# A change to a kernel

A Trainium2 kernel in raw Bass. Each change is traced through the code before it is run; then its result is given, and at the end why.

## The inputs

From the reference program:

~~~python
D_MODEL = 2048
BATCH = 1
SEQ = 256
DEPTH = 1
N_MIXERS = 2
N_HEADS = 16
HEAD_DIM = 128
N_KV_GROUPS = 4
HEADS_PER_GROUP = N_HEADS // N_KV_GROUPS
CMP_BLOCK = 32
CMP_STRIDE = 16
CMP_HIDDEN = 2 * HEAD_DIM
SEL_BLOCK = 64
SEL_TOPK = 16
WINDOW = 512
Q_BLOCK = 128
N_GATES = 3
KV_WIDTH = N_KV_GROUPS * HEAD_DIM
NSA_IN_COLS = N_HEADS * HEAD_DIM + 6 * KV_WIDTH + N_GATES * N_HEADS
REL_BUCKETS = 32
REL_MAX_DIST = 128
SSM_GROUP = 16
SSM_GROUPS = D_MODEL // SSM_GROUP
SSM_STATE = 64
D_FF = ((8 * D_MODEL + 2) // 3 + 255) // 256 * 256
N_NSA_LAYERS = (DEPTH + N_MIXERS - 1) // N_MIXERS
N_S5_LAYERS = DEPTH // N_MIXERS
RMS_EPS = 1e-6
NEG_INF = -1e30
FORCE_SCORE = 1e9
CHUNK = 64
MLSTM_HEADS = 8
MLSTM_WIDTH = D_MODEL
MLSTM_HEAD_DIM = MLSTM_WIDTH // MLSTM_HEADS
QK_CONV_WIDTH = 4
POOL_GROUPS = 4
POOL_WIDTH = D_MODEL // 2
POOL_GROUP_DIM = POOL_WIDTH // POOL_GROUPS
POOL_WINDOWS = (2, 4, 8, 16)
_drawn_inputs = setup_inputs
def setup_inputs(seed=0):
    out = dict(first_inputs(seed))
    for name, value in second_inputs(seed + 1).items():
        if name != "x":
            out[name + "_2"] = value
    return out
def setup_inputs(seed=0):
    import zlib
    import numpy as np
    out = dict(_drawn_inputs(seed))
    spreads = {}
    factors = {'mix_norm_g': 3.259,
     'cmp_pos_k': 7.917,
     'mlstm_i_bias_2': 64.0,
     'qk_conv_b_2': 8.0,
     'mlstm_norm_w_2': 3.088,
     'ffn_norm_g': 4.253,
     'cmp_pos_v': 2.715}
    for name, (base, spread) in spreads.items():
        noise = np.random.default_rng([zlib.crc32(name.encode()), seed]).standard_normal(out[name].shape)
        drawn = base * np.exp(spread * noise) if base else spread * noise
        out[name] = jnp.asarray(drawn.astype(out[name].dtype))
    for name, factor in factors.items():
        out[name] = (out[name] * factor).astype(out[name].dtype)
    return out
~~~

## The kernel

This version passes the check below. Parts that the changes do not touch are left out, as marked.

~~~python
import math
from contextlib import ExitStack, contextmanager
import numpy as np
import concourse.bass as bass
from concourse import mybir
F32 = mybir.dt.float32
F32R = mybir.dt.float32r
ACT = mybir.ActivationFunctionType
ALU = mybir.AluOpType
P = 128
S = 256
D = 2048
TT = S // P
KT = D // P
HEADS, GROUPS, DH = 16, 4, 128
HPG = HEADS // GROUPS
CB, CS = 32, 16
NC = (S - CB) // CS + 1
BUCKETS, MAX_DIST = 32, 128
FF = 5632
FKT = FF // P
CH = 2 * DH
MH, MD = 8, 256
# ... lines 24 to 27 left out
BLK, FT = 512, 4
HB, HT = BLK // 2, FT // 2
CC = 1024
NB = KT // 2
ND = FKT // 2
RING = 4
AHEAD = 3
NUP = FF // BLK
NML = 6 * NB
NMG = 3 * NB + NB // 2
# ... lines 38 to 40 left out
C_Q = C_VC + 4 * NB
C_OUT = C_Q + 4 * NB
C_UP = C_OUT + 4 * NB
C_DOWN = C_UP + 2 * NUP * NB
C_ML = C_DOWN + 4 * ND
C_MG = C_ML + 1 + 4 * NML
C_WO = C_MG + 4 * NMG
CHUNKS = C_WO + 4 * NB
# ... lines 49 to 61 stand in the diff
TRI = P + S
KC = 16
# ... lines 64 to 69 left out
MIX, FFN, FINAL, PRE = range(4)
WARM_UP = 14
ATT_SLOTS = 12
def real(gi, n):
    return n < HPG and (not isinstance(gi, int) or gi * HPG + n >= 0)
class Pos:
    def __init__(self, base, i=0, n=0):
        if isinstance(i, int):
            base, i, n = base + i * n, 0, 0
        assert n % RING == 0
        self.base, self.i, self.n = base, i, n
    def at(self, j):
        return self.base + j if self.n == 0 else self.i * self.n + (self.base + j)
    def slot(self, j):
        return (self.base + j) % RING
    def lap(self, j):
        lap = (self.base + j) // RING
        return lap if self.n == 0 else self.i * (self.n // RING) + lap
    def exists(self, j):
        return self.n != 0 or self.base + j < CHUNKS
    def after_first_lap(self, j):
        return self.n != 0 or self.base + j >= RING
class Chain:
    def __init__(self, engine, done):
        self.engine, self.done, self.start, self.k, self.i, self.per = engine, done, 0, 0, 0, 0
    def link(self, instruction):
        self.k += 1
        instruction.then_inc(self.done, 1)
        base = self.start + self.k
        self.engine.wait_ge(self.done, base if isinstance(self.i, int) else self.i * self.per + base)
# ... lines 100 to 108 left out
def program(nc, d):
    ctx = ExitStack()
    def sb(name, shape, dt=F32, scope=ctx):
        return scope.enter_context(nc.sbuf_tensor(name, shape, dt))
    def sem(name):
        return ctx.enter_context(nc.semaphore(name))
    raw = [sb(f"raw{n}", [P, CC]) for n in range(RING)]
    w_hl = [sb(f"w_hl{n}", [P, 2, CC], F32R) for n in range(RING)]
    x_hl = sb("x_hl", [P, KT, 2, S], F32R)
    h = sb("h", [P, KT, S])
    ident = sb("ident", [P, P])
    ones = sb("ones", [P, P])
    gains = sb("gains", [P, 4, KT])
    gain2 = sb("gain2", [P, KT])
    stat = sb("stat", [P, 2, S])
    sq = sb("sq", [P, FT, S])
    cross = sb("cross", [P, HT, S])
    rms = sb("rms", [P, 4, S + TT])
    rtmp = sb("rtmp", [P, S + TT])
# ... lines 128 to 152 left out
            o_hl = sb("o_hl", [P, HEADS, 2, S], F32R, scope=s1c)
# ... lines 154 to 165 left out
        f_hl = sb("f_hl", [P, FKT, 2, S], F32R, scope=s2)
        f_a = sb("f_a", [P, TT, BLK], scope=s2)
        f_b = sb("f_b", [P, TT, BLK], scope=s2)
        f_squares = f_a[:, :, :].rearrange("p t c -> p (t c)").rearrange("p (f s) -> p f s", f=FT)
    with ExitStack() as s3:
# ... lines 171 to 198 left out
        with ExitStack() as s3b:
            m_hl = sb("m_hl", [P, KT, 2, S], F32R, scope=s3b)
            m_a = sb("m_a", [P, TT, BLK], scope=s3b)
            m_b = sb("m_b", [P, TT, BLK], scope=s3b)
# ... lines 203 to 209 stand in the diff
        post_var = sb("post_var", [P, TT], scope=s4)
        post = sb("post", [P, TT], scope=s4)
# ... lines 212 to 215 left out
    sets = [ctx.enter_context(nc.psum_tensor(f"set{n}", [P, 2 * BLK], F32)) for n in range(2)]
    m_01 = ctx.enter_context(nc.psum_tensor("misc01", [P, 2 * BLK], F32))
# ... lines 218 to 220 left out
    hi_ready, lo_ready = sem("hi_ready"), sem("lo_ready")
    chunks_done = sem("chunks_done")
    taken = sem("taken")
# ... lines 224 to 229 left out
    xh_ready, x_ready = sem("xh_ready"), sem("x_ready")
    sq_ready, stats_ready, stats_sum = sem("sq_ready"), sem("stats_ready"), sem("stats_sum")
    var_ready, rms_ready = sem("var_ready"), sem("rms_ready")
# ... lines 233 to 239 left out
    pt_done, pt_ready, o_done, o_ready = sem("pt_done"), sem("pt_ready"), sem("o_done"), sem("o_ready")
    up_sig, ft_done, fh_ready, f_ready = sem("up_sig"), sem("ft_done"), sem("fh_ready"), sem("f_ready")
# ... lines 242 to 252 left out
    mn_var, mn_root, o_sig, zg_sig = sem("mn_var"), sem("mn_root"), sem("o_sig"), sem("zg_sig")
    yat_done = sem("yat_done")
    ya_made, yah_ready, ya_ready = sem("ya_made"), sem("yah_ready"), sem("ya_ready")
# ... lines 256 to 262 stand in the diff
    x_sq = [sq[:, :, :], q_t[:, :, :]] + [k_flat[:, n * FT * S:(n + 1) * FT * S].rearrange("p (a s) -> p a s", s=S) for n in range(2)]
    def sums(unit):
        both = sets[unit % 2][:, :].rearrange("p (f m s) -> p f m s", f=HT, m=2)
        return both[:, :, 0, :], both[:, :, 1, :]
    def row(n):
        return rms[:, n, 0:S]
    def rows(n, count=FT):
        return row(n).unsqueeze(1).to_broadcast([P, count, S])
    def col(n, t):
        return rms[:, n, S + t:S + t + 1]
    def flat(ap):
        return ap.rearrange("p a b -> p (a b)")
    def parts(at, j):
        w, whole = w_hl[at.slot(j)], raw[at.slot(j)][:, :]
        if at.n == 0 and at.at(j) in NARROW:
# ... lines 278 to 283 stand in the diff
    def up_set(b):
        return sets[(B_UP + b) % 2][:, :].rearrange("p (t c) -> p t c", t=TT)
# ... lines 286 to 288 left out
    def piece(tile, t, q):
        return tile[:, t, q * BLK:(q + 1) * BLK]
    def ml_block(i, b):
        if isinstance(i, int) and i == 0 and b == 0:
            return Pos(C_ML), B_ML
        return Pos(C_ML + 1 + b * NB, i, NML), B_ML + 1 + i * ML_PART + ML_UNITS[b]
# ... lines 295 to 321 left out
        for t, q, ready, count in ((0, 0, y_ready, 1), (0, 1, y_ready, 2), (0, 2, y2_ready, 1), (0, 3, y2_ready, 2),
                                   (1, 0, y_ready, 3), (1, 1, y_ready, 4), (1, 2, y2_ready, 3), (1, 3, y_ready, 5)):
# ... lines 324 to 327 left out
    def _(pool):
        own = Chain(pool, pool_own)
        g = nc.gpsimd
        for dst, name in ((rel[0:BUCKETS, :], "rel"), (ohd[:, :], "ohd")):
# ... lines 332 to 337 left out
        for dst, name in ((w2[:, :, :, :], "w2"), (pos[:, :, :], "pos"), (valid[:, :], "valid")):
# ... lines 339 to 349 left out
        def load_bias(gi):
            pool.dma_start(bias_g[:, :, :], bias[:, bass.ds(gi * HPG, HPG), :]).then_inc(bg_in, 16)
        def group(gi, first=False, last_group=False):
            for n in range(HPG):
# ... lines 354 to 364 left out
                for b, t, lo, w in ((1, 0, O_SEL, P), (1, 1, O_SEL + P, S), (2, 0, O_WIN, P), (2, 1, O_WIN + P, S)):
                    last = g.tensor_tensor(pr[:, lo:lo + w], pr[:, lo:lo + w],
# ... lines 367 to 372 stand in the diff
        group(0, first=True)
# ... lines 374 to 377 left out
        for dst, name in ((sel, "sel"), (causal, "causal"), (tri, "tri"), (g_bias[:, :], "g_bias"), (head_gain[:, :], "head_gain")):
            pool.dma_start(dst, d[name]).then_inc(decay_in, 16)
# ... lines 380 to 382 left out
        with pool.Fori(1, 4) as i:
            pool.wait_ge(cur_free, i)
# ... lines 385 to 394 stand in the diff
        a = nc.scalar.activation
        def split(at, j):
            if not at.exists(j):
                return
            act.wait_ge(raw_ready[at.slot(j)], (at.lap(j) + 1) * 16)
# ... lines 400 to 402 left out
            a(high, whole, ACT.Copy).then_inc(hi_ready, 1)
        def take_cross(done, unit, src, dst):
            act.wait_ge(chunks_done, done)
            if not isinstance(unit, int) or unit > 0:
                act.wait_ge(taken, unit)
            a(dst, src, ACT.Copy).then_inc(crossed, 1)
        def splits(at, count, extras=None, unit=None, the_set=0):
            for j in range(count):
                split(at, j + AHEAD)
                if unit is not None and j == count // 2:
                    take_cross(at.at(j), unit, sums(the_set)[1], cross[:, :, :])
                if extras and j in extras:
# ... lines 415 to 423 stand in the diff
        def square(dst, src, free, scale=1.0):
            if free is not None:
                act.wait_ge(stats_ready, free)
            return a(dst, src, ACT.Square, scale=scale)
        act.dma_start(gains[:, :, :], d["gains"]).then_inc(gains_in, 16)
# ... lines 429 to 480 left out
        def take_pt(gi, n):
# ... lines 482 to 488 left out
            a(prob_t[:, 1, :], m[3][:, 0:TRI], ACT.Copy).then_inc(pt_ready, 1)
# ... lines 490 to 499 left out
        def attentions(gi, slots=NB):
            return {s: lambda s=s: attention(gi, s) for s in range(slots)}
        splits(Pos(C_Q), NB, {0: lambda: hidden_gelu(1)}, B_Q, B_Q)
        splits(Pos(C_Q + NB), NB, attentions(0), B_Q + 2, B_Q)
# ... lines 504 to 525 stand in the diff
                act.wait_ge(rms_ready, 2)
# ... lines 527 to 529 left out
            splits(Pos(C_UP + NB, i, 2 * NB), NB)
# ... lines 531 to 548 stand in the diff
            last.then_inc(done, 1)
# ... lines 550 to 553 left out
        def ya_high(i):
            act.wait_ge(yat_done, i + 1)
            for f in range(FT):
                kt = i * FT + f
# ... lines 558 to 564 stand in the diff
                act.wait_ge(first_normed, 1)
            else:
                act.wait_ge(taken, ml_block(i, 0)[1] + 2)
# ... lines 568 to 575 left out
            def yb_high():
                act.wait_ge(yb_made, i + 1)
                a(yb_hl[:, bass.ds(i * 2, 2), 0, :], t2[:, 2:4, :], ACT.Copy).then_inc(ybh_ready, 1)
# ... lines 579 to 619 left out
        def merged_high(i):
            act.wait_ge(mgt_done, i + 1)
            a(m_hl[:, bass.ds(i * FT, FT), 0, :], by_features, ACT.Copy).then_inc(mh2_ready, 1)
# ... lines 623 to 632 left out
            splits(Pos(C_MG + 3 * NB, i, NMG), NB // 2)
# ... lines 634 to 644 stand in the diff
            elif t == 0:
# ... lines 646 to 652 left out
        def scale_out(t, q):
            a(piece(y_t, t, q), piece(y_t, t, q), ACT.Copy, scale=post[:, t:t + 1]).then_inc(y_scaled, 1)
        def post_root(t):
            act.wait_ge(post_var_ready, t + 1)
# ... lines 657 to 664 stand in the diff
        post_root(0)
# ... lines 666 to 675 left out
    def _(dve):
        own = Chain(dve, dve_own)
        v = nc.vector
        tt, stt = v.tensor_tensor, v.scalar_tensor_tensor
        def split(at, j):
# ... lines 681 to 684 left out
            tt(low, whole, high.bitcast(F32), ALU.subtract).then_inc(lo_ready, 1)
        def splits(at, count, extras=None, urgent=None, half=None):
            for j in range(count):
                if urgent and j in urgent:
                    urgent[j]()
                split(at, j + AHEAD)
                if half and j == count // 2:
                    dve.wait_ge(chunks_done, at.at(count // 2))
                    half()
                if extras and j in extras:
                    extras[j]()
            dve.wait_ge(chunks_done, at.at(count))
        def psum(number):
            return sets[number % 2][:, :].rearrange("p (f s) -> p f s", f=FT)
        def summed(dst, unit, the_set, no_cross):
            dve.wait_ge(crossed, unit + (1 - no_cross))
# ... lines 701 to 710 stand in the diff
            own.link(v.tensor_scalar(rtmp[:, 0:width], m[bank][:, 0:width], 1.0 / D, EPS, ALU.mult, ALU.add))
            v.reciprocal(rtmp[:, 0:width], rtmp[:, 0:width]).then_inc(var_ready, 1)
# ... lines 713 to 723 left out
        tt(w_hl[0][:, 1, BLK:], raw[0][:, BLK:], w_hl[0][:, 0, BLK:].bitcast(F32), ALU.subtract).then_inc(lo_ready, 1)
# ... lines 725 to 731 left out
        def add_squares(src, k, count, first):
            dve.wait_ge(sq_ready, count)
            own.link(tt(src[:, 0:2, :], src[:, 0:2, :], src[:, 2:4, :], ALU.add))
            if first:
                last = tt(stat[:, k, :], src[:, 0, :], src[:, 1, :], ALU.add)
            else:
                own.link(tt(src[:, 0, :], src[:, 0, :], src[:, 1, :], ALU.add))
                last = tt(stat[:, k, :], stat[:, k, :], src[:, 0, :], ALU.add)
            last.then_inc(stats_ready, 1)
        def take(unit, the_set, no_cross, dst, norm, scale=None):
# ... lines 742 to 746 left out
        def take_block(at, unit, the_set, no_cross, dst, norm, scale=None, free=None, **steps):
# ... lines 748 to 754 left out
        def take_tokens(number, dsts, norm, width=BLK):
# ... lines 756 to 901 left out
        def take_head(gi, n):
# ... lines 903 to 905 left out
            src = m[1][:, 0:S].rearrange(halves, t=TT)[:, :, ::-1]
# ... lines 907 to 909 left out
            tt(low, src, high.bitcast(F32), ALU.subtract).then_inc(o_ready, 1)
        def heads_out(gi, slots=NB):
            return {2 * n: lambda n=n: take_head(gi, n - 3) for n in range((slots + 1) // 2) if real(gi, n - 3)}
# ... lines 913 to 919 left out
        def softmaxes(gi, slots=NB):
            return {2 * n + 1: lambda n=n: softmax_step(gi, n) for n in range(slots // 2)}
        q_scale = DH ** -0.5
        take_block(Pos(C_Q), B_Q, B_Q, NO_CROSS_Q, q_t[:, :, ::-1], MIX, q_scale, extras={3: hidden, 6: compressed})
        take_block(Pos(C_Q + NB), B_Q + 2, B_Q, NO_CROSS_Q, q_t[:, :, ::-1], MIX, q_scale,
                   extras=heads_out(0), urgent=softmaxes(0))
# ... lines 926 to 961 stand in the diff
                dve.wait_ge(up_sig, i + 1)
# ... lines 963 to 966 left out
            dve.wait_ge(taken, i * 2 + (B_UP + 1))
            for t in range(TT):
                last = stt(f_b[:, t, :], up_set(1)[:, t, :], col(FFN, t), f_a[:, t, :], ALU.mult, ALU.mult)
            last.then_inc(taken, 1)
# ... lines 971 to 990 stand in the diff
            dve.wait_ge(zg_sig, i + 1)
            dve.wait_ge(o_sig, i + 1)
# ... lines 993 to 995 left out
        def ya_product(i):
            dve.wait_ge(taken, ml_block(i, 5)[1] + 1)
# ... lines 998 to 1006 left out
        def mlstm(i, first):
            at, number = ml_block(i, 0)
# ... lines 1009 to 1015 stand in the diff
                dve.wait_ge(rms_ready, 4)
                own.link(tt(rms[:, PRE, :], rms[:, PRE, :], rms[:, FINAL, :], ALU.mult))
                tt(t1[:, :, :], t1[:, :, :], rows(PRE), ALU.mult).then_inc(first_normed, 1)
                splits(Pos(C_ML + NB), 1)
                dve.wait_ge(crossed, B_ML + 3 - NO_CROSS_ML)
                own.link(tt(g_fm[:, :], sets[(B_ML + 2) % 2][0:2 * MH, 0:S], cross[0:2 * MH, 0, :], ALU.add))
                tt(g_fm[:, :], sets[(B_ML + 2) % 2][0:2 * MH, S:2 * S], g_fm[:, :], ALU.add).then_inc(taken, 1)
                dve.wait_ge(taken, B_ML + 3)
                tt(g_fm[:, :], g_fm[:, :], rms[0:2 * MH, PRE, 0:S], ALU.mult).then_inc(gates_normed, 1)
            else:
                splits(at, NB, {0: lambda: z_silu_tokens(i - 1), 1: lambda: ya_product(i - 1), 4: lambda: ya_low(i - 1)},
                       half=lambda: take(number, the_set, no_cross, t1[:, 0:2, :], PRE))
# ... lines 1028 to 1167 left out
        def merged_low(i):
            dve.wait_ge(mh2_ready, i + 1)
            kts = bass.ds(i * FT, FT)
            tt(m_hl[:, kts, 1, :], by_features, m_hl[:, kts, 0, :].bitcast(F32), ALU.subtract).then_inc(m_ready, 1)
        def merge(i, first):
# ... lines 1173 to 1182 left out
            tt(m_t[:, :, :], m_t[:, :, :], m_b[:, :, :], ALU.add).then_inc(mg_made, 1)
# ... lines 1184 to 1194 stand in the diff
               ALU.mult).then_inc(out_taken, 1)
# ... lines 1196 to 1201 left out
        def post_variance(t):
            dve.wait_ge(out_squared, 7 + t)
            own.link(stt(post_var[:, t:t + 1], post_sq[:, t, 3:4], 1.0 / D, post_part[:, t:t + 1], ALU.mult, ALU.add))
# ... lines 1205 to 1216 stand in the diff
        splits(last_block, NB - RING, takes_out(2) | {3: first_squares})
        for j in range(NB - RING, NB - AHEAD):
# ... lines 1219 to 1225 stand in the diff
        post_variance(1)
        dve.wait_ge(chunks_done, CHUNKS)
        take_out(3, 1)
        dve.wait_ge(post_ready, 2)
# ... lines 1230 to 1237 stand in the diff
        def await_set(number):
            if isinstance(number, int):
                if number > 1:
# ... lines 1241 to 1258 stand in the diff
            for k, kt in enumerate(kts):
                for t in range(TT):
                    o = out[:, t * BLK:(t + 1) * BLK]
                    c = slice(k * BLK, (k + 1) * BLK)
                    x = slice(t * P, (t + 1) * P)
                    mm(o, hl[:, kt, 0, x], w[:, 0, c], start=first and k == 0, stop=False, skip_group_check=True)
                    mm(o, hl[:, kt, 0, x], w[:, 1, c], start=False, stop=False, skip_group_check=True)
                    last = mm(o, hl[:, kt, 1, x], w[:, 0, c], start=False, stop=True, skip_group_check=True)
            return last
# ... lines 1268 to 1303 left out
        def unit(at, j0, number, the_set, n, ready, hl, emit, steps, first_wait=None):
# ... lines 1305 to 1314 left out
        def gemm_tokens(at, the_set, n=NB, ready=None, hl=x_hl, steps=None):
            for j in range(n):
                kts = (2 * j, 2 * j + 1)
                chunk(at, j, ready(kts[1]) if ready else None, lambda: block_tokens(at, j, sets[the_set % 2], hl, kts, j == 0))
                if steps and j in steps:
                    steps[j]()
        def gemm(at, number, the_set, n=NB, ready=None, hl=x_hl, emit=(unit_features, unit_features), steps=None,
                 first_wait=None):
            for half in range(2):
                unit(at, half * (n // 2), number + half, the_set + half, n // 2, ready if half == 0 else None, hl,
                     emit[half], steps, first_wait if half == 0 else None)
# ... lines 1326 to 1341 left out
        def stats(k, bank, count):
            pe.wait_ge(stats_ready, count)
            mm(m[bank][:, 0:S], ones[:, :], stat[:, k, :], start=True, stop=True)
            for t in range(TT):
                last = mm(m[bank][:, S + t:S + t + 1], stat[:, k, t * P:(t + 1) * P], ones[:, 0:1], start=True, stop=True)
            last.then_inc(stats_sum, 1)
# ... lines 1348 to 1462 left out
        def attentions(gi, slots=NB):
            return {s: lambda s=s: attention(gi, s) for s in range(slots)}
        gemm(Pos(C_Q), B_Q, B_Q, steps={2: hidden, 5: compressed}, first_wait=(taken, B_VC + 1))
# ... lines 1466 to 1470 left out
        await_set(B_OUT)
        at, slot = Pos(C_OUT), 0
        for block_no, j0, count in ((0, 0, 6), (1, 0, 6), (0, 6, 2), (1, 6, 2)):
            for j in range(j0, j0 + count):
                kts = (2 * j, 2 * j + 1)
# ... lines 1476 to 1513 stand in the diff
            pe.wait_ge(mpt_ready, i * 2 + 2)
            pe.wait_ge(yb_made, i + 1)
            back_by_features(hn, yat_done)
# ... lines 1517 to 1526 stand in the diff
            def gate_inputs():
# ... lines 1528 to 1604 left out
        def merged_by_features(i):
            pe.wait_ge(mg_made, i + 1)
            if not (isinstance(i, int) and i == 0):
                pe.wait_ge(m_ready, i)
            back_by_features(m_t, mgt_done)
        def merge(i, first):
            for b, (n, hl, ready) in enumerate((
                    (NB, x_hl, None), (NB, x_hl, None), (NB, ya_hl, lambda kt: (ya_ready, kt // FT + 1)),
                    (NB // 2, yb_hl, lambda kt: (yb_ready, kt // 2 + 1)))):
                if first and b == 0:
                    pe.wait_ge(o_sig, 4)
# ... lines 1616 to 1619 left out
                steps = None
                if b == 0:
                    steps = {2: lambda: ya_by_features(3)} if first else {1: lambda: merged_by_features(i - 1)}
                gemm_tokens(Pos(C_MG + b * NB, i, NMG), B_MG + b, n, ready, hl, steps)
# ... lines 1624 to 1640 stand in the diff
            else:
# ... lines 1642 to 1644 left out
            for j in range(NB if n < 3 else NB - RING):
                kts = (2 * j, 2 * j + 1)
                wait = (m_ready, kts[1] // FT + 1) if n == 0 else None
# ... lines 1648 to 1655 stand in the diff
        last.then_inc(half_out, 1)
# ... lines 1657 to 1687 left out
def blocks(w):
    k, n = w.shape
    return w.reshape(k // (2 * P), 2, P, n // BLK, BLK).transpose(3, 0, 2, 1, 4).reshape(n // BLK, k // (2 * P), P, CC)
def halves(w):
    k, n = w.shape
    return w.reshape(k // (4 * P), 4, P, n // BLK, 2, HB).transpose(3, 4, 0, 2, 1, 5).reshape(n // BLK, k // (2 * P), P, CC)
def lay_out(a):
# ... lines 1695 to 1700 left out
    first = halves(part[0])[0].reshape(2, NB // 2, P, CC).transpose(1, 0, 2, 3).reshape(NB, P, CC)
    stream = [first] + [halves(part[n])[0] for n in (1, 2, 4)]
# ... lines 1703 to 1706 left out
    stream.append(gate_chunk(w_in[:, kvw + 6 * k_width:]))
    for n, name in ((3, "cmp_w1_k"), (5, "cmp_w1_v")):
# ... lines 1709 to 1721 stand in the diff
    for name, width in (("q", D), ("k", D), ("v", D), ("o", D), ("z", D), ("gates", 2 * MH), ("u", len(POOLS) * PG),
                        ("zb", len(POOLS) * PG), ("ga", D), ("gb", D)):
# ... lines 1724 to 1739 left out
    cur = np.concatenate([
        conv.transpose(2, 4, 1, 3, 0).reshape(4, P, 2 * FT * 5),
        a["pool_scale_2"][0].reshape(4, 2, P).transpose(0, 2, 1),
        a["pool_w_2"][0].reshape(4, 2, P, PG).transpose(0, 2, 1, 3).reshape(4, P, 2 * PG),
        head,
# ... lines 1745 to 1754 stand in the diff
        "g_bias": np.broadcast_to(np.concatenate([a["mlstm_i_bias_2"][0], a["mlstm_f_bias_2"][0]]), (P, 2 * MH)),
# ... lines 1756 to 1769 left out
~~~

## The check

Each version is built for the chip and then run in the instruction-level simulator with its race detector on. The run must end, and the outputs must be finite and agree with the reference within bounds. A version can fail by a data race, a semaphore race, a deadlock, NaN or inf, wrong values, a read of memory that it has not written, or a refusal by the build. The simulator fills memory that was never written with NaN and refuses most reads of bytes that still belong to an earlier tile.

## Change 1, to the kernel above

~~~diff
--- before.py
+++ after.py
@@ -49,13 +49,13 @@
 NARROW = (C_G1, C_ML + NB)
 B_KV, B_G1, B_VC, B_Q = 0, 8, 9, 13
 B_OUT = B_Q + 2 * GROUPS
-B_UP = B_OUT + 6
+B_UP = B_OUT + 4
 B_DOWN = B_UP + 2 * NUP
-B_ML = B_DOWN + 8
+B_ML = B_DOWN + 4
 ML_UNITS, ML_PART = (0, 2, 4, 6, 7, 8), 9
 B_MG = B_ML + 1 + 4 * ML_PART
 B_WO = B_MG + 4 * 2
-NO_CROSS_Q, NO_CROSS_ML = 2, 16 + 2 * NUP
+NO_CROSS_Q, NO_CROSS_ML = 2, 10 + 2 * NUP
 LOW = 64
 PART, PARTS, HALF_ROWS = 16, 3, 64
 STACK = HALF_ROWS + PARTS * PART
@@ -203,7 +203,7 @@
             m_t = sb("m_t", [P, TT, BLK], scope=s3b)
     with ExitStack() as s4:
         y_t = sb("y_t", [P, TT, D], scope=s4)
-        h_t = sb("h_t", [P, TT, 2, BLK], scope=s4)
+        gain_row = sb("gain_row", [P, D], scope=s4)
         post_row = sb("post_row", [P, D], scope=s4)
         post_sq = sb("post_sq", [P, TT, 4], scope=s4)
         post_part = sb("post_part", [P, TT], scope=s4)
@@ -256,7 +256,8 @@
     ga_sig, gb_sig, mg_made, mgt_done, mh2_ready, m_ready = (
         sem("ga_sig"), sem("gb_sig"), sem("mg_made"), sem("mgt_done"), sem("mh2_ready"), sem("m_ready"))
     post_in, half_out, out_taken, out_squared = sem("post_in"), sem("half_out"), sem("out_taken"), sem("out_squared")
-    first_out_ready, ht_done, ht_taken = sem("first_out_ready"), sem("ht_done"), sem("ht_taken")
+    first_out_ready, rows_copied = sem("first_out_ready"), sem("rows_copied")
+    rows_in, hf_done = sem("rows_in"), sem("hf_done")
     post_var_ready, post_ready, y_scaled = sem("post_var_ready"), sem("post_ready"), sem("y_scaled")
     y_ready, y2_ready, y_out = sem("y_ready"), sem("y2_ready"), sem("y_out")
     k_flat = k_all[:, :, :].rearrange("p g k -> p (g k)")
@@ -278,6 +279,9 @@
             both = w[:, :, :].rearrange("p a c -> p (a c)").rearrange("p (k a c) -> p k a c", k=KT, a=2)
             return both[:, :, 0, :], both[:, :, 1, :], whole.rearrange("p (k c) -> p k c", k=KT)
         return w[:, 0, :], w[:, 1, :], whole
+    h_rows = h[:, :, :].rearrange("p k s -> p (k s)").rearrange("p (t d) -> p t d", t=TT)
+    def row_block(n):
+        return h_rows[:, :, n * BLK:(n + 1) * BLK]
     by_features = m_01[:, :].rearrange("p (f s) -> p f s", f=FT)
     def merge_set(b):
         return sets[(B_MG + b) % 2]
@@ -367,6 +371,9 @@
                                            sh[:, b, t:t + 1].to_broadcast([P, w]), ALU.mult)
                 last.then_inc(probs_ready, 1)
         pool.wait_ge(taken, B_Q)
+        pool.wait_ge(x_ready, KT)
+        pool.wait_ge(sq_ready, 4)
+        pool.dma_start(h_rows, d["x_rows"]).then_inc(rows_in, 16)
         pool.wait_ge(kvc_ready, 1)
         load_bias(0)
         g.memset(prob_ct[:, :].bitcast(F32), 0.0)
@@ -385,10 +392,11 @@
             g.tensor_copy(dec[:, :, :], decay[:, bass.ds(i * 2, 2), :]).then_inc(dec_ready, 1)
             pool.dma_start(cur[:, :], d["cur"][i]).then_inc(cur_in, 16)
         pool.wait_ge(chunks_done, C_WO)
-        pool.dma_start(post_row[:, :], bass.AP(tensor=d["post"].tensor, offset=0, ap=[[0, P], [1, D]])).then_inc(post_in, 16)
+        for dst, name in ((gain_row, "final"), (post_row, "post")):
+            pool.dma_start(dst[:, :], bass.AP(tensor=d[name].tensor, offset=0, ap=[[0, P], [1, D]])).then_inc(post_in, 16)
         for n, (t, q) in enumerate(((0, 2), (0, 3), (1, 2))):
             pool.wait_ge(y_scaled, n + 1)
-            g.tensor_tensor(piece(y_t, t, q), piece(y_t, t, q), h_t[:, t, q - 2, :], ALU.add).then_inc(y2_ready, 1)
+            g.tensor_tensor(piece(y_t, t, q), piece(y_t, t, q), piece(h_rows, t, q), ALU.add).then_inc(y2_ready, 1)
     @block.scalar
     def _(act):
         own = Chain(act, act_own)
@@ -415,9 +423,13 @@
                     extras[j]()
             if unit is not None:
                 take_cross(at.at(count), unit + 1, sums(the_set + 1)[1], cross[:, :, :])
-        def operand(kt, n):
+        def operand(kt, n, src=None):
             gain = gain2[:, kt] if n is None else gains[:, n, kt]
-            a(x_hl[:, kt, 0, :], h[:, kt, :], ACT.Copy, scale=gain).then_inc(xh_ready, 1)
+            a(x_hl[:, kt, 0, :], h[:, kt, :] if src is None else src, ACT.Copy, scale=gain).then_inc(xh_ready, 1)
+        def block_operand(n, gain, count):
+            act.wait_ge(hf_done, count)
+            for f in range(FT):
+                operand(bass.ds(n * FT + f, 1), gain, by_features[:, f:f + 1, :])
         def root(n, count):
             act.wait_ge(var_ready, count)
             a(rms[:, n, :], rtmp[:, :], ACT.Sqrt).then_inc(rms_ready, 1)
@@ -504,22 +516,20 @@
         with act.Fori(1, GROUPS - 1) as gi:
             splits(Pos(C_Q + NB, gi, NB), NB, attentions(gi), gi * 2 + (B_Q + 2), B_Q)
         def out_operand(n):
-            for f in range(FT):
-                act.wait_ge(taken, n * 2 + B_OUT if n else B_OUT + 1)
-                operand(bass.ds(n * FT + f, 1), FFN)
+            block_operand(n, FFN, n + 1)
         def out_square(n):
-            square(sq[:, :, :], h[:, bass.ds(n * FT, FT), :], n + 1).then_inc(sq_ready, 1)
-        splits(Pos(C_OUT), 2 * NB, attentions(3, ATT_SLOTS + 1) | {15: lambda: out_operand(0)})
-        splits(Pos(C_OUT + 2 * NB), NB, {0: lambda: out_square(0), 1: lambda: out_operand(1), 4: lambda: out_square(1)})
-        splits(Pos(C_OUT + 3 * NB), NB, {1: lambda: out_operand(2), 3: lambda: out_square(2)})
-        out_operand(3)
-        out_square(3)
+            square(sq[:, :, :], by_features, n + 1).then_inc(sq_ready, 1)
+        splits(Pos(C_OUT), 2 * NB, attentions(3, ATT_SLOTS + 1))
+        splits(Pos(C_OUT + 2 * NB), NB, {0: lambda: out_operand(0), 1: lambda: out_square(0), 3: lambda: out_operand(1),
+                                         4: lambda: out_square(1)})
+        splits(Pos(C_OUT + 3 * NB), NB, {2: lambda: out_operand(2), 3: lambda: out_square(2)})
         def up_high(i):
             act.wait_ge(ft_done, i + 1)
             a(f_hl[:, bass.ds(i * FT, FT), 0, :], by_features, ACT.Copy).then_inc(fh_ready, 1)
         def up(i, first):
             at = Pos(C_UP, i, 2 * NB)
-            splits(at, NB, {5: lambda: root(FFN, 2)} if first else {2: lambda: up_high(i - 1)})
+            splits(at, NB, {2: lambda: out_operand(3), 3: lambda: out_square(3), 6: lambda: root(FFN, 2)} if first else
+                   {2: lambda: up_high(i - 1)})
             act.wait_ge(chunks_done, at.at(NB))
             act.wait_ge(taken, i * 2 + B_UP)
             if first:
@@ -531,18 +541,17 @@
         up(0, True)
         with act.Fori(1, NUP) as i:
             up(i, False)
-        for i in range(2):
-            for b in range(2):
-                splits(Pos(C_DOWN + b * ND, i, 2 * ND), ND, {2: lambda: up_high(NUP - 1)} if i == b == 0 else None)
-                act.wait_ge(taken, i * 4 + (B_DOWN + 2 * b + 2))
-                for f in range(FT):
-                    operand(bass.ds(i * (2 * FT) + (b * FT + f), 1), None)
-                free = i * 4 + (5 + 2 * b)
-                square(sq[:, :, :], h[:, bass.ds(i * (2 * FT) + b * FT, FT), :], free).then_inc(sq_ready, 1)
-                for f in range(FT):
-                    kt = bass.ds(i * (2 * FT) + (b * FT + f), 1)
-                    last = square(f_squares[:, f, :], h[:, kt, :], None, gains[:, FINAL, kt])
-                last.then_inc(sq_ready, 1)
+        def down_operand(n):
+            block_operand(n, None, 4 + n + 1)
+        def down_squares(n):
+            square(sq[:, :, :], by_features, 5 + 2 * n).then_inc(sq_ready, 1)
+            for f in range(FT):
+                kt = n * FT + f
+                last = square(f_squares[:, f, :], by_features[:, f, :], None, gains[:, FINAL, kt:kt + 1])
+            last.then_inc(sq_ready, 1)
+        for n in range(4):
+            splits(Pos(C_DOWN + n * ND), ND, {2: lambda: up_high(NUP - 1)} if n == 0 else
+                   {2: lambda n=n: down_operand(n - 1), 3: lambda n=n: down_squares(n - 1)})
         def token_sigmoid(i, b, dst, done):
             for t in range(TT):
                 last = a(dst[:, t, :], by_tokens(i, b)[:, t, :], ACT.Sigmoid, scale=col(PRE, t))
@@ -558,7 +567,7 @@
                 last = a(ya_hl[:, kt, 0, :], by_features[:, f, :], ACT.Copy, scale=head_gain[:, kt:kt + 1])
             last.then_inc(yah_ready, 1)
         def mlstm(i, first):
-            splits(ml_block(i, 0)[0], NB, {6: lambda: root(FINAL, 3)} if first else
+            splits(ml_block(i, 0)[0], NB, {1: lambda: down_operand(3), 2: lambda: down_squares(3), 6: lambda: root(FINAL, 3)} if first else
                    {0: lambda: zg_sigmoid(i - 1), 3: lambda: ya_high(i - 1)}, ml_block(i, 0)[1], ml_set(i, 0))
             if first:
                 root(PRE, 4)
@@ -634,11 +643,9 @@
         merge(0, True)
         with act.Fori(1, 4) as i:
             merge(i, False)
-        def take_rows(n):
-            act.wait_ge(ht_done, n + 1)
-            for t in range(TT):
-                last = a(h_t[:, t, n, :], m[2 * t + n][:, :], ACT.Copy)
-            last.then_inc(ht_taken, 1)
+        def copy_rows(t, q):
+            act.wait_ge(first_out_ready, t * 2 + q + 1)
+            a(m[2 * t + q][:, :], piece(h_rows, t, q), ACT.Copy).then_inc(rows_copied, 1)
         def square_out(n, t):
             if n < 3:
                 act.wait_ge(chunks_done, C_WO + (n + 1) * NB)
@@ -657,8 +664,8 @@
             a(post[:, t:t + 1], post_var[:, t:t + 1], ACT.Sqrt).then_inc(post_ready, 1)
         def squares_out(n):
             return {t: lambda t=t: square_out(n, t) for t in range(TT)}
-        splits(Pos(C_WO), NB, {2: lambda: merged_high(3), 5: lambda: take_rows(0), 7: lambda: take_rows(1)})
-        splits(Pos(C_WO + NB), NB, squares_out(0))
+        splits(Pos(C_WO), NB, {2: lambda: merged_high(3)})
+        splits(Pos(C_WO + NB), NB, squares_out(0) | {3 + 2 * t + q: lambda t=t, q=q: copy_rows(t, q) for t in range(TT) for q in range(2)})
         splits(Pos(C_WO + 2 * NB), NB, squares_out(1))
         splits(Pos(C_WO + 3 * NB), NB, squares_out(2) | {2: lambda: a(stat[:, 0, 0:1], ones[:, 0:1], ACT.Sqrt)})
         square_out(3, 0)
@@ -701,10 +708,10 @@
             return tt(dst, sums(the_set)[0], cross[:, :, :], ALU.add)
         def halves(dst):
             return [dst[:, h * HT:(h + 1) * HT, :] for h in range(2)]
-        def operand(kt, n, count):
+        def operand(kt, n, count, src=None):
             gain = gain2[:, kt] if n is None else gains[:, n, kt]
             dve.wait_ge(xh_ready, count)
-            stt(x_hl[:, kt, 1, :], h[:, kt, :], gain, x_hl[:, kt, 0, :].bitcast(F32),
+            stt(x_hl[:, kt, 1, :], h[:, kt, :] if src is None else src, gain, x_hl[:, kt, 0, :].bitcast(F32),
                 ALU.mult, ALU.subtract).then_inc(x_ready, 1)
         def variance(count, bank=0, width=S + TT):
             dve.wait_ge(stats_sum, count)
@@ -926,36 +933,35 @@
         with own.loop(1, GROUPS - 1, 5 * HPG + 2) as gi:
             take_block(Pos(C_Q + NB, gi, NB), gi * 2 + (B_Q + 2), B_Q, NO_CROSS_Q, q_t[:, :, ::-1], MIX, q_scale,
                        extras=heads_out(gi), urgent=softmaxes(gi))
-        def add_to_h(number, kts):
-            own.link(tt(h[:, kts, :], sums(number)[0], h[:, kts, :], ALU.add))
-            tt(h[:, kts, :], sums(number)[1], h[:, kts, :], ALU.add).then_inc(taken, 1)
-        def out_operands(n, count):
-            dve.wait_ge(taken, count)
+        def add_rows(unit, n):
+            dst = row_block(n)
+            tt(dst, sets[unit % 2][:, :].rearrange("p (t c) -> p t c", t=TT), dst, ALU.add).then_inc(taken, 1)
+        def block_operands(n, gain, count):
             for f in range(FT):
-                operand(bass.ds(n * FT + f, 1), FFN, n * FT + (KT + f + 1))
+                operand(bass.ds(n * FT + f, 1), gain, count + f + 1, by_features[:, f:f + 1, :])
         def out_block(n):
-            kts = bass.ds(n * FT, FT)
-            tt(h[:, kts, :], psum(B_OUT + n), h[:, kts, :], ALU.add).then_inc(taken, 1)
+            add_rows(B_OUT + n, n)
+        def out_operands(n):
+            block_operands(n, FFN, KT + n * FT)
         def first_out():
+            dve.wait_ge(rows_in, 16)
             dve.wait_ge(chunks_done, C_OUT + 14)
             out_block(0)
         def h_squares(n):
             return lambda: add_squares(sq, 0, n + 5, n == 0)
-        splits(Pos(C_OUT), 2 * NB, heads_out(3, ATT_SLOTS + 1) | {14: first_out, 15: lambda: out_operands(0, B_OUT + 1)},
-               softmaxes(3, ATT_SLOTS))
-        for n, extras in ((2, {0: lambda: out_block(1), 1: lambda: out_operands(1, B_OUT + 2), 2: h_squares(0), 5: h_squares(1)}),
-                          (3, {1: lambda: out_operands(2, B_OUT + 4), 5: h_squares(2)})):
-            unit = B_OUT + 2 * n - 2
-            splits(Pos(C_OUT + n * NB), NB, extras,
-                   half=lambda n=n, unit=unit: add_to_h(unit, bass.ds(n * FT, HT)))
-            add_to_h(unit + 1, bass.ds(n * FT + HT, HT))
-        out_operands(3, B_OUT + 6)
+        splits(Pos(C_OUT), 2 * NB, heads_out(3, ATT_SLOTS + 1) | {14: first_out}, softmaxes(3, ATT_SLOTS))
+        out_block(1)
+        splits(Pos(C_OUT + 2 * NB), NB, {1: lambda: out_operands(0), 2: h_squares(0), 4: lambda: out_operands(1), 5: h_squares(1)})
+        out_block(2)
+        splits(Pos(C_OUT + 3 * NB), NB, {3: lambda: out_operands(2), 4: h_squares(2)})
+        out_block(3)
         def up_low(i):
             dve.wait_ge(fh_ready, i + 1)
             kts = bass.ds(i * FT, FT)
             tt(f_hl[:, kts, 1, :], by_features, f_hl[:, kts, 0, :].bitcast(F32), ALU.subtract).then_inc(f_ready, 1)
         def up(i, first):
-            splits(Pos(C_UP, i, 2 * NB), NB, {1: h_squares(3), 4: lambda: variance(2)} if first else {3: lambda: up_low(i - 1)})
+            splits(Pos(C_UP, i, 2 * NB), NB, {3: lambda: out_operands(3), 4: h_squares(3), 5: lambda: variance(2, 2)} if first else
+                   {3: lambda: up_low(i - 1)})
             if first:
                 dve.wait_ge(rms_ready, 2)
             def gated():
@@ -971,20 +977,19 @@
         up(0, True)
         with own.loop(1, NUP, 0) as i:
             up(i, False)
-        def final_squares(j):
-            return {2: lambda: add_squares(sq, 0, 9 + 2 * j, j == 0), 3: lambda: add_squares(f_squares, 1, 10 + 2 * j, j == 0)}
-        for j in range(4):
-            unit = B_DOWN + 2 * j
-            splits(Pos(C_DOWN + j * ND), ND, final_squares(j - 1) if j else {3: lambda: up_low(NUP - 1)},
-                   half=lambda unit=unit, j=j: add_to_h(unit, bass.ds(j * FT, HT)))
-            add_to_h(unit + 1, bass.ds(j * FT + HT, HT))
-            dve.wait_ge(taken, unit + 2)
-            for f in range(FT):
-                operand(bass.ds(j * FT + f, 1), None, 2 * KT + j * FT + f + 1)
+        def down_operands(n):
+            block_operands(n, None, 2 * KT + n * FT)
+        def final_squares(j, first):
+            return {first: lambda: add_squares(sq, 0, 9 + 2 * j, j == 0),
+                    first + 1: lambda: add_squares(f_squares, 1, 10 + 2 * j, j == 0)}
+        for n in range(4):
+            splits(Pos(C_DOWN + n * ND), ND, {3: lambda n=n: down_operands(n - 1)} | final_squares(n - 1, 4) if n else
+                   {3: lambda: up_low(NUP - 1)})
+            add_rows(B_DOWN + n, n)
         def second_variance():
             dve.wait_ge(rms_ready, 3)
             own.link(tt(rtmp[:, :], rms[:, FINAL, :], rms[:, FINAL, :], ALU.mult))
-            own.link(tt(rtmp[:, :], rtmp[:, :], m[1][:, 0:S + TT], ALU.mult))
+            own.link(tt(rtmp[:, :], rtmp[:, :], m[3][:, 0:S + TT], ALU.mult))
             own.link(v.tensor_scalar(rtmp[:, :], rtmp[:, :], 1.0 / D, EPS, ALU.mult, ALU.add))
             v.reciprocal(rtmp[:, :], rtmp[:, :]).then_inc(var_ready, 1)
         def z_silu_tokens(i):
@@ -1009,7 +1014,7 @@
             the_set = ml_set(i, 0)
             no_cross = NO_CROSS_ML + 3 * i
             if first:
-                splits(at, NB, final_squares(3) | {6: lambda: variance(4), 7: second_variance}, half=lambda: summed(
+                splits(at, NB, {2: lambda: down_operands(3)} | final_squares(3, 3) | {6: lambda: variance(4, 2), 7: second_variance}, half=lambda: summed(
                     t1[:, 0:2, :], number, the_set, NO_CROSS_ML).then_inc(taken, 1))
                 summed(t1[:, 2:4, :], number + 1, the_set + 1, NO_CROSS_ML).then_inc(taken, 1)
                 dve.wait_ge(taken, number + 2)
@@ -1184,11 +1189,9 @@
         merge(0, True)
         with own.loop(1, 4, 0) as i:
             merge(i, False)
-        def first_layer_out(j):
-            for kt in (2 * j + KT // 2, 2 * j + KT // 2 + 1):
-                kt %= KT
-                last = stt(h[:, kt, :], h[:, kt, :], gains[:, FINAL, kt:kt + 1], row(FINAL), ALU.mult, ALU.mult)
-            last.then_inc(first_out_ready, 1)
+        def first_layer_out(t, q):
+            stt(piece(h_rows, t, q), piece(h_rows, t, q), col(FINAL, t), gain_row[:, q * BLK:(q + 1) * BLK],
+                ALU.mult, ALU.mult).then_inc(first_out_ready, 1)
         def take_out(n, t):
             dve.wait_ge(out_squared, 2 * n + t + 1)
             tt(piece(y_t, t, n), sets[(B_WO + n) % 2][:, t * BLK:(t + 1) * BLK], post_row[:, n * BLK:(n + 1) * BLK],
@@ -1205,12 +1208,11 @@
             v.reciprocal(post_var[:, t:t + 1], post_var[:, t:t + 1]).then_inc(post_var_ready, 1)
         def finish(t, q, rows):
             stt(piece(y_t, t, q), piece(y_t, t, q), post[:, t:t + 1], rows, ALU.mult, ALU.add).then_inc(y_ready, 1)
-        def first_rows(j):
-            if j == 3:
-                merged_low(3)
-            first_layer_out(j)
-        splits(Pos(C_WO), NB, {j: lambda j=j: first_rows(j) for j in range(NB)})
-        dve.wait_ge(post_in, 16)
+        def first_rows(n):
+            dve.wait_ge(post_in, 32)
+            for t, q in (((0, 0), (0, 1)), ((1, 0), (1, 1)), ((0, 2), (0, 3)), ((1, 2), (1, 3)))[n]:
+                first_layer_out(t, q)
+        splits(Pos(C_WO), NB, {3: lambda: merged_low(3)} | {4 + n: lambda n=n: first_rows(n) for n in range(4)})
         splits(Pos(C_WO + NB), NB, takes_out(0))
         splits(Pos(C_WO + 2 * NB), NB, takes_out(1))
         last_block = Pos(C_WO + 3 * NB)
@@ -1219,7 +1221,7 @@
             split(last_block, j + AHEAD)
         post_variance(0)
         take_out(3, 0)
-        dve.wait_ge(ht_done, 4)
+        dve.wait_ge(rows_copied, 4)
         dve.wait_ge(post_ready, 1)
         finish(0, 0, m[0][:, :])
         finish(0, 1, m[1][:, :])
@@ -1230,8 +1232,8 @@
         dve.wait_ge(out_taken, 2 * 4)
         finish(1, 0, m[2][:, :])
         finish(1, 1, m[3][:, :])
-        dve.wait_ge(ht_taken, 2)
-        finish(1, 3, h_t[:, 1, 1, :])
+        dve.wait_ge(first_out_ready, 8)
+        finish(1, 3, piece(h_rows, 1, 3))
     @block.tensor
     def _(pe):
         mm = nc.tensor.matmul
@@ -1241,18 +1243,6 @@
                     pe.wait_ge(taken, number - 1)
             else:
                 pe.wait_ge(taken, number - 1)
-        def block_features(at, j, out, hl, kts, first):
-            pe.wait_ge(lo_ready, at.at(j) + 1)
-            w = w_hl[at.slot(j)]
-            for k, kt in enumerate(kts):
-                for f in range(FT):
-                    c = slice(k * BLK + f * P, k * BLK + (f + 1) * P)
-                    o = out[:, f * S:(f + 1) * S]
-                    starts = first and k == 0 and f % 2 == 0
-                    mm(o, w[:, 0, c], hl[:, kt, 0, :], start=starts, stop=False, skip_group_check=True)
-                    mm(o, w[:, 0, c], hl[:, kt, 1, :], start=False, stop=False, skip_group_check=True)
-                    last = mm(o, w[:, 1, c], hl[:, kt, 0, :], start=False, stop=True, skip_group_check=True)
-            return last
         def block_tokens(at, j, out, hl, kts, first):
             pe.wait_ge(lo_ready, at.at(j) + 1)
             w = w_hl[at.slot(j)]
@@ -1476,38 +1466,58 @@
                 if (block_no, j) == (1, 0):
                     await_set(B_OUT + 1)
                 chunk(at, slot, heads_ready(kts[1]),
-                      lambda: block_features(at, slot, sets[(B_OUT + block_no) % 2], o_hl, kts, j == 0))
+                      lambda: block_tokens(at, slot, sets[(B_OUT + block_no) % 2], o_hl, kts, j == 0))
                 if slot < ATT_SLOTS:
                     attention(3, slot)
                 slot += 1
-        for n in (2, 3):
-            gemm(Pos(C_OUT, n, NB), B_OUT + 2 * n - 2, B_OUT, hl=o_hl)
         def back_by_features(src, done):
             for f in range(FT):
                 for t in range(TT):
                     last = nc.tensor.transpose(by_features[:, f, t * P:(t + 1) * P], src[:, t, f * P:(f + 1) * P], ident[:, :])
             last.then_inc(done, 1)
+        def rows_by_features(unit, count):
+            pe.wait_ge(taken, unit + 1)
+            return back_by_features(row_block(count % 4), hf_done)
+        def out_by_features(n):
+            if n == 0:
+                pe.wait_ge(o_ready, HEADS)
+            else:
+                pe.wait_ge(x_ready, KT + FT * n)
+                pe.wait_ge(sq_ready, 4 + n)
+            rows_by_features(B_OUT + n, n)
+        out_by_features(0)
+        await_set(B_OUT + 2)
+        gemm_tokens(Pos(C_OUT + 2 * NB), B_OUT + 2, hl=o_hl, steps={2: lambda: out_by_features(1)})
+        await_set(B_OUT + 3)
+        gemm_tokens(Pos(C_OUT + 3 * NB), B_OUT + 3, hl=o_hl, steps={1: lambda: out_by_features(2)})
         def up_by_features(i):
             pe.wait_ge(taken, i * 2 + (B_UP + 2))
             if isinstance(i, int) and i == 0:
-                pe.wait_ge(var_ready, 2)
+                pe.wait_ge(x_ready, 2 * KT)
+                pe.wait_ge(sq_ready, 8)
             else:
                 pe.wait_ge(f_ready, i)
             back_by_features(f_b, ft_done)
         def up(i, first):
             await_set(i * 2 + B_UP)
             gemm_tokens(Pos(C_UP, i, 2 * NB), B_UP, ready=operand_ready(KT) if first else None,
-                        steps={3: lambda: stats(0, 0, 5)} if first else {1: lambda: up_by_features(i - 1)})
+                        steps={1: lambda: out_by_features(3), 4: lambda: stats(0, 2, 5)} if first else {1: lambda: up_by_features(i - 1)})
             await_set(i * 2 + (B_UP + 1))
             gemm_tokens(Pos(C_UP + NB, i, 2 * NB), B_UP + 1)
         up(0, True)
         with pe.Fori(1, NUP) as i:
             up(i, False)
-        for i in range(2):
-            for b in range(2):
-                gemm(Pos(C_DOWN + b * ND, i, 2 * ND), i * 4 + (B_DOWN + 2 * b), B_DOWN, n=ND, hl=f_hl,
-                     ready=(lambda kt: (f_ready, kt // FT + 1)) if b == 0 else None,
-                     steps={1: lambda: up_by_features(NUP - 1)} if i == b == 0 else None)
+        def down_by_features(n):
+            if n == 0:
+                pe.wait_ge(f_ready, NUP)
+            else:
+                pe.wait_ge(x_ready, 2 * KT + FT * n)
+                pe.wait_ge(sq_ready, 8 + 2 * n)
+            rows_by_features(B_DOWN + n, 4 + n)
+        for n in range(4):
+            await_set(B_DOWN + n)
+            gemm_tokens(Pos(C_DOWN + n * ND), B_DOWN + n, ND, (lambda kt: (f_ready, kt // FT + 1)) if n == 0 else None, f_hl,
+                        {1: (lambda: up_by_features(NUP - 1)) if n == 0 else (lambda n=n: down_by_features(n - 1))})
         def ya_by_features(i):
             pe.wait_ge(ya_made, i + 1)
             pe.wait_ge(mp_ready, i * 2 + 2)
@@ -1517,10 +1527,10 @@
         def mlstm(i, first):
             at, number = ml_block(i, 0)
             def norms():
-                stats(0, 0, 13)
-                stats(1, 1, 13)
+                stats(0, 2, 13)
+                stats(1, 3, 13)
             gemm(at, number, ml_set(i, 0), ready=operand_ready(2 * KT) if first else None,
-                 steps={5: norms} if first else {2: lambda: ya_by_features(i - 1)}, first_wait=None if first else (o_sig, i))
+                 steps={0: lambda: down_by_features(3), 5: norms} if first else {2: lambda: ya_by_features(i - 1)}, first_wait=None if first else (o_sig, i))
             if first:
                 await_set(B_ML + 2)
                 narrow(Pos(C_ML + NB), sets[(B_ML + 2) % 2])
@@ -1624,17 +1634,6 @@
         merge(0, True)
         with pe.Fori(1, 4) as i:
             merge(i, False)
-        def rows_by_tokens(n):
-            pe.wait_ge(first_out_ready, 2 * n + 2)
-            if n < 2:
-                pe.wait_ge(m_ready, 4)
-            if n >= 2:
-                pe.wait_ge(ht_taken, n - 1)
-            for t in range(TT):
-                for f in range(FT):
-                    kt = (n * FT + f + KT // 2) % KT
-                    last = nc.tensor.transpose(m[2 * t + n % 2][:, f * P:(f + 1) * P], h[:, kt, t * P:(t + 1) * P], ident[:, :])
-            last.then_inc(ht_done, 1)
         for n in range(4):
             if n < 2:
                 pe.wait_ge(taken, B_WO - 1 + n)
@@ -1648,8 +1647,6 @@
                 chunk(at, j, wait, lambda: block_tokens(at, j, out, m_hl, kts, j == 0))
                 if n * NB + j == 1:
                     merged_by_features(3)
-                if n * NB + j in (4, 6, 8, 10):
-                    rows_by_tokens((n * NB + j - 4) // 2)
         for j in range(NB - RING, NB):
             pe.wait_ge(lo_ready, at.at(j) + 1)
             last = half_tokens(at, j, out, m_hl, (2 * j, 2 * j + 1), 0, j == NB - 1)
@@ -1709,13 +1706,13 @@
         compress = a[name][0].reshape(NB, 4, P, CH).transpose(0, 2, 1, 3).reshape(NB, P, CC)
         stream.append(np.stack([blocks(part[n])[0], compress], axis=1).reshape(2 * NB, P, CC))
     stream += list(halves(w_in[:, :kvw]))
-    o = blocks(a["nsa_w_out"][0][:, :2 * BLK])
-    stream += [o[0][:6], o[1][:6], o[0][6:], o[1][6:], *halves(a["nsa_w_out"][0][:, 2 * BLK:])]
+    o = blocks(a["nsa_w_out"][0])
+    stream += [o[0][:6], o[1][:6], o[0][6:], o[1][6:], o[2], o[3]]
     up = a["ffn_w_in"][0]
     gate_part, value_part = blocks(up[:, :FF]), blocks(up[:, FF:])
     for j in range(NUP):
         stream += [gate_part[j], value_part[j]]
-    stream += list(halves(a["ffn_w_out"][0]))
+    stream += list(blocks(a["ffn_w_out"][0]))
     w2 = a["w_in_2"][0]
     at = 0
     cols = {}
@@ -1745,10 +1742,12 @@
     ], axis=2)
     return {
         "x": a["x"][0].T.reshape(KT, P, S).transpose(1, 0, 2),
+        "x_rows": a["x"][0].reshape(TT, P, D).transpose(1, 0, 2),
         "weights": np.concatenate(stream, axis=0),
         "gains": np.stack([vec(a["mix_norm_g"][0]), vec(a["ffn_norm_g"][0]), vec(a["final_norm_g"]),
                            vec(a["norm_pre_w_2"][0])], axis=1),
         "post": a["norm_post_w_2"][0].reshape(1, D),
+        "final": a["final_norm_g"].reshape(1, D),
         "rel": a["rel_bias"],
         "w2": np.stack([a["cmp_w2_k"][0].reshape(2, P, DH), a["cmp_w2_v"][0].reshape(2, P, DH)]).transpose(2, 0, 1, 3),
         "pos": np.stack([a["cmp_pos_k"][0].T, a["cmp_pos_v"][0].T], axis=1),
~~~

### Trace

1. Hunks in order.
- Constants: B_OUT=21; B_UP 27→25, B_DOWN 49→47, B_ML 57→51; NO_CROSS_ML 38→32.
- s4: `gain_row` [P,2048] replaces `h_t`.
- Semaphores: `rows_copied`, `rows_in`, `hf_done` replace `ht_done`, `ht_taken`.
- `h_rows` views `h` as [P,2,2048].
- Pool: loads `x_rows` over `h`, loads `gain_row`, adds from `h_rows`.
- ACT: operands and squares read `by_features` (misc01); `copy_rows` writes m[0..3].
- DVE: `add_rows`, operands from PSUM, variances on banks 2 and 3, `first_layer_out` by rows.
- PE: token GEMMs for the out and down blocks, `rows_by_features`, stats on banks 2 and 3; `rows_by_tokens` removed.
- Host: out and down weights through `blocks`; `x_rows` and `final` added.

2. Unit numbers. Out takes 4 units, 21..24; up 22, 25..46; down 4, 47..50. Set parity at B_UP, B_DOWN and B_ML stays odd. Units without a cross before ML: 2+4+22+4=32, which equals 10+22. The numbers agree.

3. Can the DMA into `h` overtake readers of the old x? Pool waits `x_ready, KT` and `sq_ready, 4`. The first covers the 16 DVE operands, each of which follows its ACT operand through `xh_ready`. The second covers the four squares. DVE's first use is behind `dve.wait_ge(rows_in, 16)`, a full DMA count. Layout: x_rows[p,t,d]=x[128t+p,d], and `block_tokens` gives the same token halves.

4. Out blocks. Chunk order is block 0 j0-5, block 1 j0-5, block 0 j6-7, block 1 j6-7. `first_out` waits C_OUT+14, when block 0 is whole. `out_block(1)` follows the sixteenth chunk. `add_rows` raises `taken` to 22, 23, 24, 25.
PE `out_by_features(0)` waits `o_ready, 16` and taken 22, so the last read of m[1] is over. ACT waits hf_done 1; DVE waits xh_ready 17..20.
For n=1, PE waits x_ready 20, sq_ready 5 and taken 23 after chunk 2. ACT reaches square 0 at slot 1 and needs hf_done 2 only at slot 3. Splits run three chunks ahead, so PE chunks 0..2 never need the blocked slot. No cycle.
n=2: x_ready 24, sq_ready 6, step 1, ACT slot 2. `out_square(1)` needs stats_ready 2, given by DVE at slot 2 after sq_ready 5.

5. Up, first trip. `out_by_features(3)` comes after chunk 1; chunks 6 and 7 are the first to need kt 12..15, written at DVE slot 3. `stats(0, 2, 5)` follows chunk 4; DVE `h_squares(3)` at slot 4 brings 5. `variance(2, 2)` at slot 5 reads bank 2, then ACT root at slot 6. The transposes of up block 0 wait for `taken` 27, which DVE raises after its operands and after `up_sig`, which follows ACT's square, covering both readers of misc01. Middle and last trips use `f_ready, i` as before.

6. Down. n=0 carries the last up_high and up_low. At n=1, PE waits f_ready 11 and taken 48, then transposes row block 0; hf_done becomes 5, which ACT awaits as 4+0+1. DVE counts 33..36. At n=3 the transpose of block 2 waits x_ready 40, sq_ready 12. `down_squares(n)` waits 5+2n, both adds of the previous pair, which also frees `f_squares`.

7. First mLSTM block. PE does `down_by_features(3)` after chunk 0 with taken 51, x_ready 44, sq_ready 14. ACT operand 3 is at slot 1 and squares at slot 2; DVE operands at slot 2, adds at 3 and 4 with sq_ready 15 and 16; norms after chunk 5 wait 13 = 5+8. Variance on bank 2 at slot 6, then m[3] at slot 7. Order holds.

8. Does `f_squares` (scope s2) meet scope s3 memory? The add of `f_squares` now runs at slot 4, after the `half` call at j==4 that writes `t1[:, 0:2, :]`; formerly it ran at slot 3. If t1 lay over f_a this would clobber it. f_a starts after f_hl, which takes 90112 bytes. The s3 declarations and the pool gates are left out, so the printed lines do not decide this. It stays as risk.

9. ACT and DVE on one PSUM bank. `block_operand` issues four ACT reads; each increments `xh_ready`, and DVE reads `by_features[:, f:f+1, :]` after its own count. While DVE reads f=0 in bank 0, ACT may read f=1 of the same bank, and `out_square` reads both banks without waiting for DVE. The Trainium skill's PSUM page says two engines on one bank × quadrant collide even read against read. No printed wait separates them. The values and address ordering are unaffected, since both only read; whether the check's detector counts a read pair is not printed. This is the sharpest exposure.

10. Correction to step 9's reach: writes in misc01 are ordered against both readers by waits such as those on x_ready, sq_ready and `taken`, so only read pairs are loose.

11. Tail. `gain_row` is 8192 bytes, as was h_t: [P,2,2,512]. Both post_in DMAs are awaited at 32. gain_row is now filled at chunks_done C_WO, earlier than h_t was; what s3 held there is left out. The neighbouring post_row is loaded at the same point. `first_layer_out` order (0,0),(0,1),(1,0),(1,1) gives counts 1..4, matching `t * 2 + q + 1`. DVE's `merged_low(3)` at slot 3 precedes these, so ACT's write to m[0], m[1] is behind its read of misc01. `finish` waits rows_copied 4. Pool's adds follow `y_scaled`, itself downstream of DVE work after the row results. `finish(1, 3, ...)` waits 8.

12. Operand rules. `add_rows` has one PSUM input; operand `stt` has one PSUM tensor plus SBUF. The ACT write to PSUM is fp32. Transposes are fp32 into one bank each. `start` per t opens a separate 2 KiB bank. Host chunks: out 6+6+2+2+8+8=32, down 4×22=88, both matching the offsets.

13. Weighing. Counts, parity, layouts and queues agree everywhere printed. The open items are the read/read bank sharing in step 9 and the memory overlap in step 8; either would surface as a race. The riskiest new access is the DMA over `h`, closed by `pool.wait_ge(x_ready, KT)` and `pool.wait_ge(sq_ready, 4)`. The forecast is a pass, with a data race as the main alternative.

Verdict before the run: it passes the check (chance of passing: 62 in 100).

### Result

The version failed with a data race.

~~~text
PsumBankConflict: PSUM bank conflict (core 0): DVE READ(misc01) and the earlier Activation READ(misc01) both use PSUM bank 4, partitions 0-31, and nothing orders them: the earlier instruction is Activation instruction #331 and engine DVE is only synchronized with Activation instructions through #330.
Prior Instruction I-954 : ACT Activation wait:S[stats_ready]>=1 out=[dt.float32@sq_set:[[1024, 128], [1, 1024]]] in=[dt.float32@misc01_set:[[1024, 128], [1, 1024]], 0, 1, 0] func=ActivationFunctionType.Square  update:S[sq_ready]++1
Current Instruction I-3653 : DVE TensorScalarPtr wait:S[xh_ready]>=17 out=[dt.float32r@x_hl_set+256:[[8192, 128], [1, 256]]] in=[dt.float32@misc01_set:[[1024, 128], [1, 256]], dt.float32@gains_set+16:[[64, 128], [1, 1]], dt.float32@x_hl_set:[[8192, 128], [1, 256]]] op0=AluOpType.mult reverse0=False op1=AluOpType.subtract reverse1=False apply_transpose=False is_tensor_scalar_addr=False is_scalar_tensor_tensor=True is_tensor_tensor_scan=False negate_second_output=False  update:S[x_ready]++1
~~~

## Why change 1 failed

Another version passed the same check. Against the failing version (the hunks that bear on the fault; 5 others are left out):

~~~diff
--- before.py
+++ after.py
@@ -518,11 +518,12 @@
         def out_operand(n):
             block_operand(n, FFN, n + 1)
         def out_square(n):
+            act.wait_ge(x_ready, KT + FT * (n + 1))
             square(sq[:, :, :], by_features, n + 1).then_inc(sq_ready, 1)
         splits(Pos(C_OUT), 2 * NB, attentions(3, ATT_SLOTS + 1))
-        splits(Pos(C_OUT + 2 * NB), NB, {0: lambda: out_operand(0), 1: lambda: out_square(0), 3: lambda: out_operand(1),
-                                         4: lambda: out_square(1)})
-        splits(Pos(C_OUT + 3 * NB), NB, {2: lambda: out_operand(2), 3: lambda: out_square(2)})
+        splits(Pos(C_OUT + 2 * NB), NB, {0: lambda: out_operand(0), 2: lambda: out_square(0), 4: lambda: out_operand(1),
+                                         6: lambda: out_square(1)})
+        splits(Pos(C_OUT + 3 * NB), NB, {2: lambda: out_operand(2), 4: lambda: out_square(2)})
         def up_high(i):
             act.wait_ge(ft_done, i + 1)
             a(f_hl[:, bass.ds(i * FT, FT), 0, :], by_features, ACT.Copy).then_inc(fh_ready, 1)
@@ -544,6 +545,7 @@
         def down_operand(n):
             block_operand(n, None, 4 + n + 1)
         def down_squares(n):
+            act.wait_ge(x_ready, 2 * KT + FT * (n + 1))
             square(sq[:, :, :], by_features, 5 + 2 * n).then_inc(sq_ready, 1)
             for f in range(FT):
                 kt = n * FT + f
@@ -938,7 +940,7 @@
             tt(dst, sets[unit % 2][:, :].rearrange("p (t c) -> p t c", t=TT), dst, ALU.add).then_inc(taken, 1)
         def block_operands(n, gain, count):
             for f in range(FT):
-                operand(bass.ds(n * FT + f, 1), gain, count + f + 1, by_features[:, f:f + 1, :])
+                operand(bass.ds(n * FT + f, 1), gain, count + FT, by_features[:, f:f + 1, :])
         def out_block(n):
             add_rows(B_OUT + n, n)
         def out_operands(n):
~~~

The message pairs ACT's `square(sq[:, :, :], by_features, n + 1)` (I-954, ACT #331) with DVE's first block operand (I-3653), both reading PSUM bank 4, partitions 0-31. After the transposes, ACT issues four operand copies, raising `xh_ready` to 17..20, then the square. That square waits only for `stats_ready` 1, which has nothing to do with DVE's reads of `by_features`. DVE waits for `xh_ready` 17, and the message puts it in step with ACT only through #330. Nothing orders the square and the DVE read. The passing kernel read `h` in SBUF in these lines, so no PSUM bank was shared.

The repair adds `act.wait_ge(x_ready, KT + FT * (n + 1))` before the out squares and `act.wait_ge(x_ready, 2 * KT + FT * (n + 1))` before the down squares. These waits put each square after DVE's four reads of the same block, which removes the reported pair. The repair also moves three of the four out squares and one out operand to later slots, and changes DVE's count to `count + FT`, so that DVE's own wait covers all four ACT copies. The message does not call for that last change: the copies stand before the square, so DVE was already synchronized with them through #330.

The deciding rule, in the message and the Trainium skill's PSUM page, is that two engines must not use one bank and quadrant together, two reads included. On a chip an overlap raises `PSUM_COLLISION` and mostly returns wrong data to the readers (not run).

The trace in hindsight. Step 9 found the real cause, including that `out_square` reads both banks without waiting for DVE. It then went wrong with "The values and address ordering are unaffected, since both only read". The PSUM page it cites says that colliding reads return wrong data. Its other pair, ACT reading f=1 while DVE reads f=0, was not loose in the reported block: the four copies precede the square, #331, and the message has DVE synchronized through #330. Step 13 called this an open item and forecast a pass, although step 9 had found no wait between the readers. The printed waits, `stats_ready` on ACT and `xh_ready` on DVE, decided it before the run.

Steps 4 to 7 checked only counts, writes and cycles. "Order holds" in step 7 is false for the same reader pair in the last down block.

Step 8's concern about `f_squares` and `t1` was not reported. The printed hunks of the passing version do not touch `final_squares(3, 3)` or the `half` write beside it, but 5 hunks are left out, so this run does not settle that concern.

To carry over. When a change moves operands that ScalarE and VectorE both read from SBUF to PSUM, look for a wait between every pair of their accesses to one bank and quadrant, reads against reads included. If no wait separates a pair, forecast a bank conflict.
